# A change to a kernel

A Trainium2 kernel in raw Bass. Each change is traced through the code before it is run; then its result is given, and at the end why.

## The inputs

From the reference program:

~~~python
D_MODEL = 2048
BATCH = 1
SEQ = 256
DEPTH = 1
GRID_W = 64
NA_HEADS = 8
NA_HEAD_DIM = 128
NA_WIDTH = NA_HEADS * NA_HEAD_DIM
NA_MAX_ROWS = 8
NA_COLS = 16
S5_GROUP = 16
S5_GROUPS = 64
S5_WIDTH = S5_GROUP * S5_GROUPS
S5_STATE = 64
D_FF = 256 * (-(-8 * D_MODEL // (3 * 256)))
IN_COLS = 3 * NA_WIDTH + S5_WIDTH + 2 * D_MODEL
LN_EPS = 1e-5
DEEPNORM_ALPHA = (2.0 * DEPTH) ** 0.25
DEEPNORM_BETA = (8.0 * DEPTH) ** -0.25
kernel_name = "hybrid_natten_s5_gated_deepnorm"
_drawn_inputs = setup_inputs
def setup_inputs(seed: int = 0) -> dict:
    key = jax.random.key(seed)
    ks = jax.random.split(key, 32)
    f32 = jnp.float32
    L = DEPTH
    nrm = lambda k, shape, sc: jax.random.normal(k, shape, f32) * sc
    n = jnp.arange(S5_STATE, dtype=f32)
    return {
        "x": nrm(ks[0], (BATCH, SEQ, D_MODEL), 1.0),
        "w_in": nrm(ks[1], (L, D_MODEL, IN_COLS), D_MODEL ** -0.5),
        "b_gate": nrm(ks[2], (L, 2 * D_MODEL), 0.02),
        "na_rpb": nrm(ks[3], (L, NA_HEADS, 2 * NA_MAX_ROWS - 1, 2 * NA_COLS - 1), 0.1),
        "w_na_out": nrm(ks[4], (L, NA_WIDTH, D_MODEL), NA_WIDTH ** -0.5),
        "s5_a_re": -0.5 + nrm(ks[5], (L, 2, S5_GROUPS, S5_STATE), 0.01),
        "s5_a_im": math.pi * n + nrm(ks[6], (L, 2, S5_GROUPS, S5_STATE), 0.01),
        "s5_log_dt": jax.random.uniform(ks[7], (L, 2, S5_GROUPS), f32, math.log(1e-3), math.log(1e-1)),
        "s5_b_re": nrm(ks[8], (L, 2, S5_GROUPS, S5_STATE, S5_GROUP), (2 * S5_GROUP) ** -0.5),
        "s5_b_im": nrm(ks[9], (L, 2, S5_GROUPS, S5_STATE, S5_GROUP), (2 * S5_GROUP) ** -0.5),
        "s5_c_re": nrm(ks[10], (L, 2, S5_GROUPS, S5_GROUP, S5_STATE), (2 * S5_STATE) ** -0.5),
        "s5_c_im": nrm(ks[11], (L, 2, S5_GROUPS, S5_GROUP, S5_STATE), (2 * S5_STATE) ** -0.5),
        "s5_d": nrm(ks[12], (L, S5_GROUPS, S5_GROUP), 1.0),
        "w_glu": nrm(ks[13], (L, S5_WIDTH, S5_WIDTH), S5_WIDTH ** -0.5),
        "b_glu": nrm(ks[14], (L, S5_WIDTH), 0.02),
        "w_s5_out": nrm(ks[15], (L, S5_WIDTH, D_MODEL), S5_WIDTH ** -0.5),
        "w_out": nrm(ks[16], (L, D_MODEL, D_MODEL), DEEPNORM_BETA * D_MODEL ** -0.5),
        "ln1_g": 1.0 + nrm(ks[17], (L, D_MODEL), 0.02),
        "ln1_b": nrm(ks[18], (L, D_MODEL), 0.02),
        "w_ffn_gate": nrm(ks[19], (L, D_MODEL, D_FF), D_MODEL ** -0.5),
        "w_ffn_up": nrm(ks[20], (L, D_MODEL, D_FF), D_MODEL ** -0.5),
        "w_ffn_down": nrm(ks[21], (L, D_FF, D_MODEL), DEEPNORM_BETA * D_FF ** -0.5),
        "ln2_g": 1.0 + nrm(ks[22], (L, D_MODEL), 0.02),
        "ln2_b": nrm(ks[23], (L, D_MODEL), 0.02),
    }
def setup_inputs(seed=0):
    import zlib
    import numpy as np
    out = dict(_drawn_inputs(seed))
    spreads = {}
    factors = {'b_gate': 52.792,
     'na_rpb': 8.0,
     's5_a_re': 64.0,
     's5_a_im': 60.592,
     's5_log_dt': 62.0,
     's5_b_re': 64.0,
     's5_b_im': 64.0,
     's5_c_re': 64.0,
     's5_c_im': 64.0,
     'b_glu': 56.612,
     'ln1_g': 2.712,
     'ln1_b': 2.726,
     'ln2_g': 8.015,
     'ln2_b': 8.153}
    for name, (base, spread) in spreads.items():
        noise = np.random.default_rng([zlib.crc32(name.encode()), seed]).standard_normal(out[name].shape)
        drawn = base * np.exp(spread * noise) if base else spread * noise
        out[name] = __import__('jax').numpy.asarray(drawn.astype(out[name].dtype))
    for name, factor in factors.items():
        out[name] = (out[name] * factor).astype(out[name].dtype)
    return out
~~~

## The kernel

This version passes the check below. Parts that the changes do not touch are left out, as marked.

~~~python
from contextlib import ExitStack
import numpy as np
import concourse.bass as bass
from concourse import mybir
F32 = mybir.dt.float32
F32R = mybir.dt.float32r
I32 = mybir.dt.int32
ALU = mybir.AluOpType
ACT = mybir.ActivationFunctionType
AX = mybir.AxisListType
P = 128
T = 256
TT = T // P
D = 2048
KD = D // P
HEADS = 8
DH = 128
GRID_W = 64
ROWS = T // GRID_W
# ... lines 20 to 22 left out
SW = 1024
KS = SW // P
GROUPS = 64
# ... lines 26 to 40 left out
TILES = 8
Q = 4
NB = T // Q
AT, BT = 4, 8
BASE = 2 * AT + 2 * BT
O_AC, O_AS, O_BC, O_BS = 0, AT, 2 * AT, 2 * AT + BT
TOK = np.arange(T).reshape(NB, Q).T.reshape(-1)
# ... lines 48 to 54 left out
H_WO = H_S5O + KD
H_FF = H_WO + 4 * (KD // 2)
# ... lines 57 to 79 left out
def build(nc, wstream, xT, xtok, bc_rows, params, bias, cols, lnrows, out):
    ctx = ExitStack()
    with ctx:
# ... lines 83 to 85 left out
        def sem(name):
            return ctx.enter_context(nc.semaphore(name))
# ... lines 88 to 94 left out
        lnm = at("lnm", [P, TT, 8], F32, 73.375)
# ... lines 96 to 102 left out
        scratch = at("scratch", [P, 32, GROUPS], F32, 74)
        sq = at("sq", [P, 2, GROUPS], F32, 82)
# ... lines 105 to 109 left out
        ef = at("ef", [P, 4, TILES, NB], F32, 168)
# ... lines 111 to 113 left out
        kp = at("kp", [P, 2, Q, GROUPS], F32, 186)
        lp = at("lp", [P, 2, Q, GROUPS], F32, 188)
        r4 = at("r4", [P, GROUPS], F32, 190)
        base = at("base", [P, GROUPS, BASE], F32, 190.25)
        pt = at("pt", [P, 4, 256], F32, 196.25)
        pb = at("pb", [P, 512], F32, 128)
# ... lines 120 to 122 left out
        bcn = at("bcn", [P, 2, 2, 2, TILES, 16], F32, 202.25)
# ... lines 124 to 126 left out
        S = at("S", [P, TT, T], F32, 216.25)
# ... lines 128 to 131 left out
        hp = at("hp", [P, TT, D], F32, 162)
# ... lines 133 to 136 left out
        mrow = at("mrow", [P, TT, P], F32, 206.25)
# ... lines 138 to 140 left out
        ps = [ctx.enter_context(nc.psum_tensor(f"bank{i}", [P, 512], F32)) for i in range(8)]
        VB, YB, AB, WB = 3, 5, 6, 7
        u_dram = nc.dram_tensor("u_dram", [P, KS, T], F32, kind="Internal").ap()
# ... lines 144 to 147 left out
        uv_copied, loop_copied, res_added = sem("uv_copied"), sem("loop_copied"), sem("res_added")
# ... lines 149 to 151 left out
        col_landed, par_landed = sem("col_landed"), sem("par_landed")
        const_step = sem("const_step")
        par_step, angles_ready, par_done, tab_step = sem("par_step"), sem("angles_ready"), sem("par_done"), sem("tab_step")
        zeroed = sem("zeroed")
# ... lines 156 to 161 stand in the diff
        w_round, w_evac = sem("w_round"), sem("w_evac")
        v_staged = [sem("v_staged0"), sem("v_staged1")]
        bias_staged = [sem("bias_staged0"), sem("bias_staged1")]
        v_ready, v_read = sem("v_ready"), sem("v_read")
        tab_prod, tab_ready, e_mirror, e_ready, r_ready = (sem(n) for n in ("tab_prod", "tab_ready", "e_mirror", "e_ready", "r_ready"))
        w_formed, z_scanned, p_formed, s_ready = (sem(n) for n in ("w_formed", "z_scanned", "p_formed", "s_ready"))
# ... lines 168 to 173 left out
        glu_sig, glu_y, glu_hi, glu_lo = (sem(n) for n in ("glu_sig", "glu_y", "glu_hi", "glu_lo"))
        so_gated, mix_ready, mix_hi, mix_lo = sem("so_gated"), sem("mix_ready"), sem("mix_hi"), sem("mix_lo")
# ... lines 176 to 182 stand in the diff
        in_cross, x_cross, x_summed = sem("in_cross"), sem("x_cross"), sem("x_summed")
        g_cross, g_summed, u_cross, u_summed = (sem(n) for n in ("g_cross", "g_summed", "u_cross", "u_summed"))
        ln2_norm, ln2_gain, ln2_mul = sem("ln2_norm"), sem("ln2_gain"), sem("ln2_mul")
        ln2_turned, mrow_ready, ln2_row, ones_ready, warm_ready = (
            sem(n) for n in ("ln2_turned", "mrow_ready", "ln2_row", "ones_ready", "warm_ready"))
# ... lines 188 to 222 left out
        def _(sp):
# ... lines 224 to 232 left out
            def stage_bc(f):
                sp.dma_start(bcn[:, f % 2, :, :, :, :].rearrange("p b r t n -> p (b r t n)"), bc_rows[:, f, :]
                             ).then_inc(bc_staged[f % 2], 16)
# ... lines 236 to 304 left out
            sp.dma_start(lnrow[:, 1, 1536:D], lnrows[3:4, 1536:D].to_broadcast([P, 512])).then_inc(ln2_landed, 16)
# ... lines 306 to 311 left out
            for i in LN2_STORES:
# ... lines 313 to 317 left out
                sp.dma_start(out[t * P:(t + 1) * P, b], hp[:, t, b]).then_inc(stored, 16)
            sp.wait_ge(stored, 16 * len(LN2_STORES))
        @block.gpsimd
        def _(pool):
# ... lines 322 to 329 left out
            pool.memset(lnm[:, :, 7:8], 1.0).then_inc(ones_ready, 1)
# ... lines 331 to 353 left out
            ac, as_ = base[:, :, O_AC:O_AC + AT], base[:, :, O_AS:O_AS + AT]
            bc, bs = base[:, :, O_BC:O_BC + BT], base[:, :, O_BS:O_BS + BT]
            step(pool.memset(bc[:, :, 0:1], 1.0))
            step(pool.memset(bs[:, :, 0:1], 0.0))
            pool.wait_ge(angles_ready, 1)
            square(*(scratch[:, i, :].rearrange("p (g o) -> p g o", o=1) for i in (13, 14)))
# ... lines 360 to 366 left out
                cmul(bc[:, :, n:2 * n], bs[:, :, n:2 * n], bc[:, :, 0:n], bs[:, :, 0:n], n)
            def a_rows():
# ... lines 369 to 414 stand in the diff
                v, b = hp[:, n // 4, n % 4 * 512:n % 4 * 512 + 512], slice(n % 4 * 512, n % 4 * 512 + 512)
                pool.wait_ge(mid_ready, 2 * n + 2)
# ... lines 417 to 421 left out
            for n, i in enumerate(LN2_POOL):
                v, b = hp[:, i // 4, i % 4 * 512:i % 4 * 512 + 512], slice(i % 4 * 512, i % 4 * 512 + 512)
# ... lines 424 to 428 left out
        def _(act):
            def split_hi(m, c):
# ... lines 431 to 433 left out
                act.activation(whi[:, c % SPL, :], raw[:, c % RAW, :], ACT.Copy).then_inc(hi_ready, 1)
            def store_v(b):
                act.wait_ge(uv_copied, KS + 2 * b + 2)
                act.dma_start(v_dram[:, 512 * b:512 * b + 512].rearrange("(t p) n -> p t n", p=P), vout[:, :, :]
                              ).then_inc(v_stored[b], 16)
            def spread_b(f):
                act.wait_ge(b_formed, 2 * f + 2)
# ... lines 441 to 444 left out
                for g in range(2):
                    h = slice(64 * g, 64 * g + 64)
                    act.activation(bp[h, :, :, :, 16 * g:16 * g + 16].rearrange("p r t j n -> p (r t j) n"),
                                   pt[h, :, :].rearrange("p a (m n) -> p (a m) n", n=16), ACT.Copy).then_inc(b_spread, 1)
            def spread_c(f):
                act.wait_ge(c_formed, 2 * f + 2)
                if f == 0:
                    act.wait_ge(zeroed, 3)
                if f >= 2:
                    act.wait_ge(y_done, 2 * f - 2)
                for g in range(2):
                    h = slice(64 * g, 64 * g + 64)
                    act.activation(cp[h, f % 2, :, :, 1:Q + 1, 16 * g:16 * g + 16].rearrange("p r t j n -> p (r t) j n"),
                                   mt[h, :, :, :].rearrange("p i a (t j n) -> p (i a t) j n", j=Q, n=16), ACT.Copy
                                   ).then_inc(c_spread, 1)
            def form_c0(f):
                act.wait_ge(bc_staged[f % 2], 16 * (f // 2) + 16)
# ... lines 462 to 465 left out
                for g in range(2):
                    h = slice(64 * g, 64 * g + 64)
                    act.activation(cp[h, f % 2, :, :, 0, 16 * g:16 * g + 16].rearrange("p r t n -> p (r t) n"),
                                   bcn[h, f % 2, 1, :, :, :].rearrange("p r t n -> p (r t) n"), ACT.Copy).then_inc(c0_ready, 1)
            def decay_row(f):
# ... lines 471 to 475 left out
                act.activation(rr[:, :, 1:NB], r4[:, TILES * f:TILES * f + TILES].rearrange("p (t o) -> p t o", o=1)
                               .to_broadcast([P, TILES, NB - 1]), ACT.Copy).then_inc(r_ready, 1)
            def mirror(f):
                h = NB // 2
                act.wait_ge(tab_ready, 2 * f + 2)
                act.activation(ef[:, 0, :, 0:h], ef[:, 0, :, NB - 1:h - 1:-1], ACT.Copy).then_inc(e_mirror, 1)
                act.activation(ef[:, 2, :, 0:h], ef[:, 2, :, NB - 1:h - 1:-1], ACT.Copy, scale=-1.0).then_inc(e_mirror, 1)
                act.wait_ge(e_mirror, 2 * f + 2)
                act.activation(ef[:, 1::2, :, :].rearrange("p e t n -> p e (t n)"),
                               ef[:, 2:3, :, :].rearrange("p e t n -> p e (t n)").to_broadcast([P, 2, TILES * NB]), ACT.Copy,
                               scale=-1.0).then_inc(e_ready, 1)
            def keep_wb(f, g):
# ... lines 488 to 490 left out
                act.activation(wb[:, g % 2, 4 * (g // 2):4 * (g // 2) + 4, :].rearrange("p t n -> p (t n)"), ps[WB][:, :],
                               ACT.Copy).then_inc(w_evac, 1)
            def keep_lags(f):
# ... lines 494 to 496 left out
                act.activation(lags[:, :, :].rearrange("p m n -> p (m n)"), ps[WB][:, 0:224], ACT.Copy).then_inc(w_evac, 1)
# ... lines 498 to 501 left out
            def cross_in(t, c):
                act.wait_ge(w_used, c + 1)
                act.activation(u[:, t, :], ps[bank_of(N_U + t)][:, T:2 * T], ACT.Copy).then_inc(in_cross, 1)
            act.dma_start(scratch[:, 0:3, :], params).then_inc(par_landed, 16)
            for i in range(XP):
                act.wait_ge(x_landed[i], 16)
                act.activation(act16[:, 2 * i:2 * i + 2, 0, :], xraw[:, 2 * i:2 * i + 2, :], ACT.Copy).then_inc(x_hi, 1)
                if i < 2:
                    act.wait_ge(raw_landed[0] if i else half_landed, 16)
                    act.activation(whi[:, 0, 512 * i:512 * i + 512], raw[:, 0, 512 * i:512 * i + 512], ACT.Copy
                                   ).then_inc(hi_ready if i else half_hi, 1)
                elif i in X_TO_W and X_TO_W[i] < 3:
                    split_hi(0, X_TO_W[i])
            for c in range(3, H_LOOP):
# ... lines 516 to 520 left out
                    act.wait_ge(uv_copied, t + 1)
                    act.dma_start(u_dram[:, t, :], u[:, t, :]).then_inc(u_stored, 16)
                if c == 14:
# ... lines 524 to 533 stand in the diff
                    mirror(0)
                if c == 31:
                    keep_lags(0)
# ... lines 537 to 544 left out
            def softmax_norm(f):
                act.wait_ge(sum_inv, f + 1)
                for t in range(TT):
                    act.activation(S[:, t, :], S[:, t, :], ACT.Copy, scale=sm[:, 3, t:t + 1]).then_inc(p_ready, 1)
# ... lines 549 to 553 left out
            def pt_copy(f):
# ... lines 555 to 557 left out
                act.activation(PT[:, :, :].rearrange("p t n -> p (t n)"), ps[AB][:, :], ACT.Copy).then_inc(pt_ready, 1)
            def attn_hi(f):
                act.wait_ge(pv_done, f + 1)
                act.activation(act8a[:, f, 0, :], ps[AB][:, 0:T], ACT.Copy).then_inc(att_hi, 1)
            def loop_copy(f, o):
# ... lines 563 to 565 left out
                act.activation(loop_home(f, o), ps[bank_of(N_LOOP + o)][:, T:2 * T], ACT.Copy).then_inc(loop_cross, 1)
            for f in range(HEADS):
                for j in range(PER_F):
# ... lines 569 to 578 left out
                    if f == 0:
                        if j == 1:
                            act.wait_ge(w_used, H_V + 16)
                            act.wait_ge(v_stored[0], 16)
                            for t in range(TT):
                                act.activation(vout[:, t, :], ps[bank_of(N_V + 2 + t)][:, :], ACT.Copy).then_inc(uv_copied, 1)
# ... lines 585 to 656 left out
            def glu_split(t):
                act.wait_ge(glu_y, t + 1)
                act.activation(act8b[:, t, 0, :], u[:, t, :], ACT.Copy).then_inc(glu_hi, 1)
            def mix_split(t):
                act.wait_ge(mix_ready, t + 1)
                act.activation(act16[:, t, 0, :], ga[:, t, :], ACT.Copy).then_inc(mix_hi, 1)
            for j in range(8):
                split_hi(0, H_GLU + j)
                t = 8 + j
                act.activation(ga[:, t, :], ga[:, t, :], ACT.Sigmoid, bias=col[:, t:t + 1]).then_inc(ga_sig, 1)
# ... lines 667 to 672 left out
            for j in range(8):
# ... lines 674 to 685 left out
                for t in (2 * j, 2 * j + 1):
                    act.activation(gs[:, t, :], gs[:, t, :], ACT.Sigmoid, bias=col[:, 16 + t:17 + t]).then_inc(gs_sig, 1)
# ... lines 688 to 698 left out
            def load_sqrt(e):
                if e > 0:
                    act.wait_ge(sqrt_loaded, e)
                act.activation(lnm[:, 0, 5:6], eps1[:, :], ACT.Sqrt).then_inc(sqrt_loaded, 1)
            def mid_split_hi(n, b):
                act.wait_ge(mid_ready, n + 1)
                act.activation(mid[:, bass.ds(n, 1), 0, :], ev2[:, b:b + 1, :], ACT.Copy).then_inc(mid_hi, 1)
            def cross_gate(m, i, b, c):
                act.wait_ge(w_used, 12 * m + (H_FF + c + 1))
                act.activation(gsum[:, b, :], ps[bank_of(N_FF + 2 * i)][:, T:2 * T], ACT.Copy).then_inc(g_cross, 1)
            def cross_up(n, i, b, used):
# ... lines 710 to 712 left out
                act.activation(usum[:, b, :], ps[bank_of(N_FF + (2 * i + 1) % 6)][:, T:2 * T], ACT.Copy).then_inc(u_cross, 1)
# ... lines 714 to 718 left out
            for c in range(3):
                split_hi(0, H_FF + c)
            act.wait_ge(const_step, 2)
# ... lines 722 to 727 stand in the diff
                if g >= 2:
                    act.wait_ge(hT_lo, g - 1)
                act.activation(hT[:, g % 2, 0, :], ps[4 + g % 2][:, 0:T], ACT.Identity, scale=col[:, 40 + t:41 + t],
                               bias=col[:, 56 + t:57 + t]).then_inc(hT_f32, 1)
# ... lines 732 to 737 stand in the diff
                split_hi(0, H_FF + c)
                if c == 6:
                    cross_gate(0, 0, 0, 4)
                if c == 7:
                    gate(0, 0, 0)
                    cross_up(0, 0, 0, H_FF + 6)
# ... lines 744 to 746 left out
                if c == 9:
                    gate(1, 1, 1)
                    cross_up(1, 1, 1, H_FF + 8)
# ... lines 750 to 781 left out
            load_sqrt(1)
            act.wait_ge(ln_step, 2)
# ... lines 784 to 794 stand in the diff
                dve.wait_ge(hi_ready, 12 * m + (c + 1))
                dve.tensor_tensor(wlo[:, c % SPL, :], raw[:, c % RAW, :], whi[:, c % SPL, :].bitcast(F32), ALU.subtract
                                  ).then_inc(lo_ready, 1)
            def low(o, full, hi, s):
                dve.tensor_tensor(o, full, hi.bitcast(F32), ALU.subtract).then_inc(s, 1)
# ... lines 800 to 804 left out
            (ARE, AIM, DT, X, Y, NI, RR, EM, EX, H1, H2, SH, CH, CY, SY, KR, KI, T0, T1, T2, P0, P1) = (
                scratch[:, i, :] for i in range(22))
# ... lines 807 to 812 left out
            def reduce_exp(v):
                ts(T0, v, -87.0, 88.5, ALU.max, ALU.min)
                ts(NI, T0, 1.4426950408889634, MAGIC, ALU.mult, ALU.add)
                ts(NI, NI, MAGIC, None, ALU.subtract)
                stt(RR, NI, -LN2_HI, T0, ALU.mult, ALU.add)
                stt(RR, NI, -LN2_LO, RR, ALU.mult, ALU.add)
            def exp_poly(part):
                if part == 0:
                    ts(P0, RR, EXP_C[-1], None, ALU.mult)
                for c in EXP_C[-2:1:-1] if part == 0 else EXP_C[1::-1]:
                    stt(P0, P0, c, RR, ALU.add, ALU.mult)
                if part == 1:
                    stt(P0, P0, 1.0, RR, ALU.add, ALU.mult)
# ... lines 826 to 832 left out
            def angles():
                ts(NI, Y, 1.0 / (2 * np.pi), MAGIC, ALU.mult, ALU.add)
                ts(NI, NI, MAGIC, None, ALU.subtract)
                for c in TWO_PI:
                    stt(Y, NI, -c, Y, ALU.mult, ALU.add)
                ts(H1, Y, 0.5, None, ALU.mult)
                tt(H2, H1, H1, ALU.mult)
            def sines():
                ts(P0, H2, SIN_C[-1], None, ALU.mult)
                for c in SIN_C[-2::-1]:
                    stt(P0, P0, c, H2, ALU.add, ALU.mult)
                stt(SH, P0, 1.0, H1, ALU.add, ALU.mult)
            def cosines():
                ts(P0, H2, COS_C[-1], None, ALU.mult)
                for c in COS_C[-2::-1]:
                    stt(P0, P0, c, H2, ALU.add, ALU.mult)
                ts(CH, P0, 1.0, None, ALU.add)
            def whole_angles():
                stt(SY, SH, 2.0, CH, ALU.mult, ALU.mult)
                stt(P1, SH, -2.0, SH, ALU.mult, ALU.mult)
                ts(CY, P1, 1.0, None, ALU.add)
                dve.tensor_copy(T0, CY).then_inc(angles_ready, 1)
            pair = lambda i: scratch[:, i:i + 2, :]
            both_ways = lambda v, n: v.rearrange("p (r o) g -> p r o g", o=1).to_broadcast([P, 2, n, GROUPS])
            prods = lambda n: (scratch[:, 17 + i * 2 * n:17 + (i + 1) * 2 * n, :].rearrange("p (r n) g -> p r n g", r=2)
                               for i in range(2))
            def gains(part):
                if part == 0:
                    tt(lp[:, :, 0, :], pair(13), scratch[:, 8:9, :].to_broadcast([P, 2, GROUPS]), ALU.mult)
                    tt(H1, EM, CY, ALU.mult)
# ... lines 863 to 865 left out
                    tt(T2, T0, T1, ALU.add)
                    step(dve.reciprocal(T2, T2))
                else:
                    tt(pair(17), pair(9), pair(0), ALU.mult)
                    tt(pair(20), pair(9), scratch[:, 1::-1, :], ALU.mult)
                    tt(KR, T0, T1, ALU.add)
                    tt(KI, P0, P1, ALU.subtract)
                    tt(pair(15), pair(15), scratch[:, 19:20, :].to_broadcast([P, 2, GROUPS]), ALU.mult)
            def powers(part):
# ... lines 875 to 893 left out
                else:
                    a, b = prods(3)
                    d = part - 3
                    half = lambda v: v.rearrange("p n (f d q) -> p n f d q", d=2, q=4)[:, :, :, d, :]
# ... lines 898 to 903 left out
            def form_c(f, r):
                wide = lambda v: v.rearrange("p (t j n) -> p t j n", j=Q, n=16)
                lo, hi = (mt[:, i, :, :].rearrange("p a n -> p (a n)") for i in range(2))
                cr, ci = (bcn[:, f % 2, 1, i, :, :].rearrange("p t (o n) -> p t o n", o=1).to_broadcast([P, TILES, Q, 16])
                          for i in range(2))
                lr, li = (lp[:, i, :, TILES * f:TILES * f + TILES].rearrange("p j (t o) -> p t j o", o=1)
                          .to_broadcast([P, TILES, Q, 16]) for i in range(2))
                n = 4 * f + 2 * r
                if r == 0:
                    dve.wait_ge(bc_staged[f % 2], 16 * (f // 2) + 16)
                    if f >= 1:
                        dve.wait_ge(s_ready, 2 * f)
                    dve.tensor_tensor(wide(lo), cr, lr, ALU.mult).then_inc(c_prod, 1)
                    dve.tensor_tensor(wide(hi), ci, li, ALU.mult).then_inc(c_prod, 1)
                    dve.wait_ge(c_prod, n + 2)
                    dve.tensor_tensor(lo, lo, hi, ALU.subtract).then_inc(c_formed, 1)
                else:
                    dve.wait_ge(c_formed, 2 * f + 1)
                    dve.tensor_tensor(wide(hi), cr, li, ALU.mult).then_inc(c_prod, 1)
# ... lines 923 to 969 stand in the diff
                    powers(j - 15)
                elif j in (18, 19, 20):
                    powers(j - 16)
            dve.memset(S[:, :, :], 0.0).then_inc(warm_ready, 1)
            for i in range(XP):
                dve.wait_ge(x_hi, i + 1)
                low(act16[:, 2 * i:2 * i + 2, 1, :], xraw[:, 2 * i:2 * i + 2, :], act16[:, 2 * i:2 * i + 2, 0, :], x_lo)
                if i < 2:
# ... lines 978 to 986 stand in the diff
                split_lo(0, j)
                if j in U_EVAC:
# ... lines 989 to 991 left out
                parameters(j)
            for j in range(LAG, 16):
# ... lines 994 to 1002 stand in the diff
                        dve.tensor_copy(vout[:, t, :], ps[bank_of(N_V + t)][:, :]).then_inc(uv_copied, 1)
            swapped = lambda v: v[:, ::-1, :]
            def scan(f, d):
                i = 2 * f + d
                v = ps[VB + d][:, :].rearrange("p (c n) -> p c n", c=2)
                e = ef[:, :, 4 * d:4 * d + 4, :].rearrange("p e t n -> p e (t n)")
                z = sb[:, d, :, :]
                dve.wait_ge(c_spread, 2 * f + 2)
                if i > 0:
                    dve.wait_ge(s_ready, i)
                dve.wait_ge(e_ready, f + 1)
                dve.wait_ge(v_ready, i + 1)
                dve.tensor_tensor(mt[:, 0, :, :], v, e[:, 0:1, :].to_broadcast([P, 2, 4 * NB]), ALU.mult).then_inc(v_read, 1)
# ... lines 1016 to 1025 left out
            def turn_back(f, d):
# ... lines 1027 to 1030 left out
                dve.tensor_tensor(mt[:, 0, :, :], z, e[:, 0:1, :].to_broadcast([P, 2, 4 * NB]), ALU.mult).then_inc(p_formed, 1)
                dve.tensor_tensor(mt[:, 1, :, :], swapped(z), e[:, 2:4, :], ALU.mult).then_inc(p_formed, 1)
                dve.wait_ge(p_formed, 2 * i + 2)
                dve.tensor_tensor(z, mt[:, 0, :, :], mt[:, 1, :, :], ALU.add).then_inc(s_ready, 1)
# ... lines 1035 to 1060 left out
            for f in range(HEADS):
                for j in range(PER_F):
# ... lines 1063 to 1068 stand in the diff
                        turn_back(f, j // 2 - 1)
                    if j == (10 if f < HEADS - 1 else 8):
# ... lines 1071 to 1075 left out
                    if f + 1 < KS and j in (5, 7):
# ... lines 1077 to 1150 left out
            def residual(n, h, t, b):
# ... lines 1152 to 1156 left out
                dve.scalar_tensor_tensor(out=v, in0=v, scalar=ALPHA, in1=ps[bank_of(n)][:, :], op0=ALU.mult, op1=ALU.add
                                         ).then_inc(res_added, 1)
# ... lines 1159 to 1164 left out
            def moments():
                dve.wait_ge(stat_ready, 8)
                for t in range(TT):
                    dve.bn_aggr(lnm[:, t, 0:2], stats[:, t, :, :].rearrange("p a b -> p (a b)")).then_inc(var_ready, 1)
                dve.wait_ge(var_ready, TT)
                dve.wait_ge(sd_ready, 1)
                dve.reciprocal(lnm[:, :, 2:3], lnm[:, :, 4:5]).then_inc(ln_step, 1)
                dve.wait_ge(ln_step, 1)
                dve.scalar_tensor_tensor(out=lnm[:, :, 3:4], in0=lnm[:, :, 0:1], scalar=-1.0, in1=lnm[:, :, 2:3],
                                         op0=ALU.mult, op1=ALU.mult).then_inc(ln_step, 1)
                dve.wait_ge(ln_step, 2)
            def variance(t):
                dve.wait_ge(stat_ready, 15 + t)
                dve.bn_aggr(lnm[:, t, 0:2], stats[:, t, :, :].rearrange("p a b -> p (a b)")).then_inc(var_ready, 1)
            def scale_shift(t):
                dve.wait_ge(sd_ready, 2 + t)
                dve.reciprocal(lnm[:, t, 2:3], lnm[:, t, 4:5]).then_inc(ln_step, 1)
                dve.wait_ge(ln_step, 3 + 2 * t)
                dve.scalar_tensor_tensor(out=lnm[:, t, 6:7], in0=lnm[:, t, 0:1], scalar=-1.0, in1=lnm[:, t, 2:3],
                                         op0=ALU.mult, op1=ALU.mult).then_inc(ln_step, 1)
            for j in range(32):
                split_lo(0, H_WO + j)
# ... lines 1187 to 1192 left out
                if j % 8 == 1 and j > 8:
                    for t in range(TT):
                        b = j // 8 - 1
                        residual(N_WO + 2 * b + t, H_WO + 8 * b + 7, t, b)
            split_lo(0, H_FF)
            for t in range(TT):
# ... lines 1199 to 1207 stand in the diff
                if g > 1:
                    dve.wait_ge(hT_lo, g - 1)
                dve.tensor_scalar(hT[:, g % 2, 1, :], ps[6 + g % 2][:, 0:T], col[:, 40 + t:41 + t], col[:, 56 + t:57 + t],
                                  ALU.mult, ALU.add).then_inc(hT_odd, 1)
# ... lines 1212 to 1215 left out
            for g in range(8):
                if g < 7:
                    gain_odd(g + 1)
                dve.wait_ge(hT_hi, g + 1)
# ... lines 1220 to 1229 stand in the diff
                        split_lo(m, H_FF + 4 * i + q)
                        if q == 1:
# ... lines 1232 to 1297 left out
        def _(pe):
# ... lines 1299 to 1311 left out
            def prod_b(c, act, k0, banks, start, stop, rows_apart=False):
                s = c % SPL
                for n in range(2 * TT):
                    t, i = (n // 2, n % 2) if rows_apart else (n % 2, n // 2)
                    hi, lo = (w[:, s, i * 512:(i + 1) * 512] for w in (whi, wlo))
# ... lines 1317 to 1333 left out
            def keep_busy(bank, count):
                for i in range(count):
                    pe.matmul(bank[:, 0:T], S[:, 0, 0:P], S[:, 0, :], start=True, stop=True)
# ... lines 1337 to 1385 left out
            def s5_out(f, d):
# ... lines 1387 to 1397 left out
                for j in range(Q):
                    for r in range(2):
                        for q in range(4):
                            s = sb[:, d, r, q * NB:q * NB + NB - 1]
                            lo = j * NB + (0 if d else 1)
# ... lines 1403 to 1473 left out
            for j in range(24):
# ... lines 1475 to 1477 left out
                if j == 3:
                    pe.wait_ge(v_read, 4 * KS)
                if j == 5:
                    pe.wait_ge(w_evac, W_ROUNDS * KS)
# ... lines 1482 to 1485 left out
            for j in range(KD):
                wait_bank(N_S5O + j)
                wait_split(0, H_S5O + j)
                if j == 0:
                    pe.wait_ge(glu_lo, KS)
                prod_w(0, H_S5O + j, act8b, 0, 8, ps[bank_of(N_S5O + j)], True, True)
            for j in range(32):
# ... lines 1493 to 1496 left out
                wait_split(0, H_WO + j)
                if j < 8:
# ... lines 1499 to 1505 stand in the diff
                    pe.wait_ge(hT_f32, g - 1)
                    pe.wait_ge(hT_odd, g - 1)
                for e in range(2):
                    for t in range(TT):
                        mm = pe.transpose(ps[4 + 2 * e + g % 2][:, t * P:(t + 1) * P],
                                          hp[:, t, (2 * g + e) * P:(2 * g + e + 1) * P], ident[:, :])
# ... lines 1512 to 1517 left out
            pe.wait_ge(res_added, 6)
            keep_busy(ps[0], 9)
            for g in range(3):
                h_rows(g)
            for c, (o, h) in enumerate(FF_ORDER):
                if h == 0:
                    wait_bank(N_FF + o)
                wait_split(0, H_FF + c)
# ... lines 1526 to 1529 left out
            def ff(m, count=3):
                for i in range(count):
                    for q in range(4):
# ... lines 1533 to 1535 left out
                        wait_split(m, H_FF + 4 * i + q)
                        prod_w(m, H_FF + 4 * i + q, act16, 8 * (q % 2), 8, ps[bank_of(n)], q % 2 == 0, q % 2 == 1)
# ... lines 1538 to 1550 left out
                       j == 4 * (KF // 2) - 1)
            def turn_shift(t):
                pe.wait_ge(ln_step, 4 + 2 * t)
# ... lines 1554 to 1561 stand in the diff
                    turn_shift(1)
                pe.wait_ge(mrow_ready, t + 1)
                pe.matmul(ps[LN2_BANKS[n]][:, :], mrow[0:2, t, :], lnrow[0:2, 1, b], start=True, stop=True).then_inc(ln2_row, 1)
def kernel(**inputs):
# ... lines 1566 to 1595 left out
    bias = np.full((HEADS, 2, GRID_W, TT, ROWS, GRID_W), -1e30, np.float32)
# ... lines 1597 to 1602 left out
    bias = bias.transpose(0, 3, 1, 2, 4, 5).reshape(HEADS, T, T)[:, TOK][:, :, TOK]
    bias = bias.reshape(HEADS, TT, P, T).transpose(0, 2, 1, 3).reshape(HEADS, P, TT * T)
# ... lines 1605 to 1618 left out
~~~

## The check

Each version is built for the chip and then run in the instruction-level simulator with its race detector on. The run must end, and the outputs must be finite and agree with the reference within bounds. A version can fail by a data race, a semaphore race, a deadlock, NaN or inf, wrong values, a read of memory that it has not written, or a refusal by the build. The simulator fills memory that was never written with NaN and refuses most reads of bytes that still belong to an earlier tile.

## Change 1, to the kernel above

~~~diff
--- before.py
+++ after.py
@@ -156,6 +156,7 @@
         v_stored = [sem("v_stored0"), sem("v_stored1")]
         u_stored, u4_staged = sem("u_stored"), [sem("u4_staged0"), sem("u4_staged1")]
         bc_staged = [sem("bc_staged0"), sem("bc_staged1")]
+        base_ready = sem("base_ready")
         bp_prod, b_formed, b_spread = sem("bp_prod"), sem("b_formed"), sem("b_spread")
         c_prod, c_formed, c_spread, c0_ready = sem("c_prod"), sem("c_formed"), sem("c_spread"), sem("c0_ready")
         lags_kept, lags_stored, tb_staged = sem("lags_kept"), sem("lags_stored"), sem("tb_staged")
@@ -176,7 +177,7 @@
         xtok_landed, ln1_landed, ln2_landed = sem("xtok_landed"), sem("ln1_landed"), sem("ln2_landed")
         stat_ready, sqrt_loaded, var_ready, sd_ready, ln_step, norm_ready = (
             sem(n) for n in ("stat_ready", "sqrt_loaded", "var_ready", "sd_ready", "ln_step", "norm_ready"))
-        hT_odd = sem("hT_odd")
+        hT_odd, norm_second = sem("hT_odd"), sem("norm_second")
         hT_psum, hT_f32, hT_hi, hT_lo, h_step = (sem(n) for n in ("hT_psum", "hT_f32", "hT_hi", "hT_lo", "h_step"))
         g_silu, mid_ready, mid_hi, mid_lo = (sem(n) for n in ("g_silu", "mid_ready", "mid_hi", "mid_lo"))
         loop_cross = sem("loop_cross")
@@ -369,46 +370,8 @@
                 for n in (1, 2):
                     square(*q1)
                     cmul(ac[:, :, n:2 * n], as_[:, :, n:2 * n], ac[:, :, 0:n], as_[:, :, 0:n], n)
-            def form_b(f):
-                wide = lambda v: v.rearrange("p (t n m) -> p t n m", n=Q, m=16)
-                lo, hi = (pt[:, 2 * i:2 * i + 2, :].rearrange("p a n -> p (a n)") for i in range(2))
-                br, bi = (bcn[:, f % 2, 0, r, :, :].rearrange("p t (o n) -> p t o n", o=1).to_broadcast([P, TILES, Q, 16])
-                          for r in range(2))
-                kr, ki = (kp[:, r, :, TILES * f:TILES * f + TILES].rearrange("p j (t o) -> p t j o", o=1)
-                          .to_broadcast([P, TILES, Q, 16]) for r in range(2))
-                pool.wait_ge(bc_staged[f % 2], 16 * (f // 2) + 16)
-                pool.wait_ge(tab_ready, 2 * f)
-                pool.tensor_tensor(wide(lo), br, kr, ALU.mult).then_inc(bp_prod, 1)
-                pool.tensor_tensor(wide(hi), bi, ki, ALU.mult).then_inc(bp_prod, 1)
-                pool.wait_ge(bp_prod, 4 * f + 2)
-                pool.tensor_tensor(lo, lo, hi, ALU.add).then_inc(b_formed, 1)
-                pool.wait_ge(b_formed, 2 * f + 1)
-                pool.tensor_tensor(wide(hi), br, ki, ALU.mult).then_inc(bp_prod, 1)
-                pool.tensor_tensor(wide(pb[:, :]), bi, kr, ALU.mult).then_inc(bp_prod, 1)
-                pool.wait_ge(bp_prod, 4 * f + 4)
-                pool.tensor_tensor(hi, hi, pb[:, :], ALU.subtract).then_inc(b_formed, 1)
-            def table(f):
-                t = [pt[:, i, :].rearrange("p (t a b) -> p t a b", a=AT, b=BT) for i in range(4)]
-                rows = base[:, TILES * f:TILES * f + TILES, :]
-                a_c, a_s = (rows[:, :, o:o + AT].rearrange("p t (a o) -> p t a o", o=1).to_broadcast([P, TILES, AT, BT])
-                            for o in (O_AC, O_AS))
-                b_c, b_s = (rows[:, :, o:o + BT].rearrange("p t (o b) -> p t o b", o=1).to_broadcast([P, TILES, AT, BT])
-                            for o in (O_BC, O_BS))
-                pool.wait_ge(b_formed, 2 * f + 2)
-                pool.wait_ge(b_spread, 2 * f + 2)
-                for i, (a, b) in enumerate(((a_c, b_c), (a_s, b_s), (a_s, b_c), (a_c, b_s))):
-                    pool.tensor_tensor(t[i], a, b, ALU.mult).then_inc(tab_prod, 1)
-                pool.wait_ge(tab_prod, 4 * f + 4)
-                if f > 0:
-                    pool.wait_ge(s_ready, 2 * f)
-                half = [pt[:, i, :].rearrange("p (t n) -> p t n", t=TILES) for i in range(4)]
-                pool.tensor_tensor(ef[:, 0, :, NB // 2:NB], half[0], half[1], ALU.subtract).then_inc(tab_ready, 1)
-                pool.tensor_tensor(ef[:, 2, :, NB // 2:NB], half[2], half[3], ALU.add).then_inc(tab_ready, 1)
             a_rows()
-            for f in range(KS):
-                table(f)
-                if f + 1 < KS:
-                    form_b(f + 1)
+            pool.memset(sq[:, 0, :], 0.0).then_inc(base_ready, 1)
             pool.wait_ge(ln1_landed, 32)
             pool.wait_ge(hT_psum, 8)
             for n in range(8):
@@ -524,10 +487,10 @@
                     form_c0(0)
                 if c == 24:
                     spread_b(0)
-                if c == 26:
-                    spread_c(0)
                 if c in (27, 28, 29, 30):
                     keep_wb(0, c - 27)
+                if c == 29:
+                    spread_c(0)
                 if c == 28:
                     decay_row(0)
                 if c == 30:
@@ -722,6 +685,12 @@
             load_sqrt(0)
             act.wait_ge(var_ready, 2)
             act.activation(lnm[:, :, 4:5], lnm[:, :, 1:2], ACT.Sqrt, bias=eps1[:, :]).then_inc(sd_ready, 1)
+            def normalise_second(b):
+                v = hp[:, 1, b * 512:(b + 1) * 512]
+                act.activation(v, v, ACT.Identity, scale=lnm[:, 1, 2:3], bias=lnm[:, 1, 3:4]).then_inc(norm_second, 1)
+            act.wait_ge(ln_step, 2)
+            normalise_second(0)
+            normalise_second(1)
             for g in range(8):
                 t = 2 * g
                 act.wait_ge(hT_psum, g + 1)
@@ -732,6 +701,8 @@
                 act.wait_ge(hT_f32, g + 1)
                 act.wait_ge(hT_odd, g + 1)
                 act.activation(act16[:, 2 * g:2 * g + 2, 0, :], hT[:, g % 2, :, :], ACT.Copy).then_inc(hT_hi, 1)
+                if g < 2:
+                    normalise_second(2 + g)
                 if g == 5:
                     split_hi(0, H_FF + 3)
             for c in range(4, 12):
@@ -784,11 +755,12 @@
             for t in range(TT):
                 act.wait_ge(var_ready, 3 + t)
                 act.activation(lnm[:, t, 4:5], lnm[:, t, 1:2], ACT.Sqrt, bias=eps1[:, :]).then_inc(sd_ready, 1)
+            for t in range(TT):
+                act.wait_ge(ln2_turned, t + 1)
+                act.activation(mrow[0:2, t, :], ps[4][0:2, t * P:(t + 1) * P], ACT.Copy).then_inc(mrow_ready, 1)
                 act.wait_ge(ln_step, 4 + 2 * t)
                 v = hp[:, t, 1536:D]
                 act.activation(v, v, ACT.Identity, scale=lnm[:, t, 2:3], bias=lnm[:, t, 6:7]).then_inc(ln2_norm, 1)
-                act.wait_ge(ln2_turned, t + 1)
-                act.activation(mrow[0:2, t, :], ps[4][0:2, t * P:(t + 1) * P], ACT.Copy).then_inc(mrow_ready, 1)
         @block.vector
         def _(dve):
             def split_lo(m, c):
@@ -923,47 +895,71 @@
                     dve.tensor_tensor(wide(mc[:, :]), ci, lr, ALU.mult).then_inc(c_prod, 1)
                     dve.wait_ge(c_prod, n + 2)
                     dve.tensor_tensor(hi, hi, mc[:, :], ALU.add).then_inc(c_formed, 1)
-            def form_b0(r):
+            def form_b(f, r):
                 wide = lambda v: v.rearrange("p (t n m) -> p t n m", n=Q, m=16)
                 lo, hi = (pt[:, 2 * i:2 * i + 2, :].rearrange("p a n -> p (a n)") for i in range(2))
-                br, bi = (bcn[:, 0, 0, i, :, :].rearrange("p t (o n) -> p t o n", o=1).to_broadcast([P, TILES, Q, 16])
+                br, bi = (bcn[:, f % 2, 0, i, :, :].rearrange("p t (o n) -> p t o n", o=1).to_broadcast([P, TILES, Q, 16])
                           for i in range(2))
-                kr, ki = (kp[:, i, :, 0:TILES].rearrange("p j (t o) -> p t j o", o=1)
+                kr, ki = (kp[:, i, :, TILES * f:TILES * f + TILES].rearrange("p j (t o) -> p t j o", o=1)
                           .to_broadcast([P, TILES, Q, 16]) for i in range(2))
                 if r == 0:
-                    dve.wait_ge(bc_staged[0], 16)
+                    dve.wait_ge(bc_staged[f % 2], 16 * (f // 2) + 16)
+                    if f > 0:
+                        dve.wait_ge(tab_ready, 2 * f)
                     dve.tensor_tensor(wide(lo), br, kr, ALU.mult).then_inc(bp_prod, 1)
                     dve.tensor_tensor(wide(hi), bi, ki, ALU.mult).then_inc(bp_prod, 1)
-                    dve.wait_ge(bp_prod, 2)
+                    dve.wait_ge(bp_prod, 4 * f + 2)
                     dve.tensor_tensor(lo, lo, hi, ALU.add).then_inc(b_formed, 1)
                 else:
-                    dve.wait_ge(b_formed, 1)
+                    dve.wait_ge(b_formed, 2 * f + 1)
                     dve.tensor_tensor(wide(hi), br, ki, ALU.mult).then_inc(bp_prod, 1)
                     dve.tensor_tensor(wide(pb[:, :]), bi, kr, ALU.mult).then_inc(bp_prod, 1)
-                    dve.wait_ge(bp_prod, 4)
+                    dve.wait_ge(bp_prod, 4 * f + 4)
                     dve.tensor_tensor(hi, hi, pb[:, :], ALU.subtract).then_inc(b_formed, 1)
+            def table(f):
+                t = [pt[:, i, :].rearrange("p (t a b) -> p t a b", a=AT, b=BT) for i in range(4)]
+                rows = base[:, TILES * f:TILES * f + TILES, :]
+                a_c, a_s = (rows[:, :, o:o + AT].rearrange("p t (a o) -> p t a o", o=1).to_broadcast([P, TILES, AT, BT])
+                            for o in (O_AC, O_AS))
+                b_c, b_s = (rows[:, :, o:o + BT].rearrange("p t (o b) -> p t o b", o=1).to_broadcast([P, TILES, AT, BT])
+                            for o in (O_BC, O_BS))
+                if f == 0:
+                    dve.wait_ge(base_ready, 1)
+                dve.wait_ge(b_spread, 2 * f + 2)
+                for i, (a, b) in enumerate(((a_c, b_c), (a_s, b_s), (a_s, b_c), (a_c, b_s))):
+                    dve.tensor_tensor(t[i], a, b, ALU.mult).then_inc(tab_prod, 1)
+                dve.wait_ge(tab_prod, 4 * f + 4)
+                if f > 0:
+                    dve.wait_ge(s_ready, 2 * f)
+                half = [pt[:, i, :].rearrange("p (t n) -> p t n", t=TILES) for i in range(4)]
+                dve.tensor_tensor(ef[:, 0, :, NB // 2:NB], half[0], half[1], ALU.subtract).then_inc(tab_ready, 1)
+                dve.tensor_tensor(ef[:, 2, :, NB // 2:NB], half[2], half[3], ALU.add).then_inc(tab_ready, 1)
             def parameters(j):
                 if j == 3:
+                    dve.wait_ge(par_landed, 16)
+                    reduce_exp(DT)
+                elif j == 4:
                     exp_poly(0)
                     exp_poly(1)
-                elif j == 4:
+                elif j == 5:
                     exp_out(None, DT)
                     tt(X, ARE, DT, ALU.mult)
                     tt(Y, AIM, DT, ALU.mult)
-                elif j == 5:
+                elif j == 6:
+                    angles()
+                elif j == 7:
+                    sines()
+                elif j == 8:
+                    cosines()
+                elif j == 9:
+                    whole_angles()
+                elif j == 10:
                     reduce_exp(X)
-                elif j in (6, 7):
-                    exp_poly(j - 6)
-                elif j == 8:
+                elif j == 11:
+                    exp_poly(0)
+                elif j == 12:
+                    exp_poly(1)
                     exp_out(EM, EX)
-                elif j == 9:
-                    angles()
-                elif j == 10:
-                    sines()
-                elif j == 11:
-                    cosines()
-                elif j == 12:
-                    whole_angles()
                 elif j in (13, 14):
                     gains(j - 13)
                 elif j in (15, 16):
@@ -978,9 +974,6 @@
                     b = slice(512 * i, 512 * i + 512)
                     dve.wait_ge(hi_ready if i else half_hi, 1)
                     low(wlo[:, 0, b], raw[:, 0, b], whi[:, 0, b], lo_ready if i else half_lo)
-                    if i == 0:
-                        dve.wait_ge(par_landed, 16)
-                        reduce_exp(DT)
                 elif i in X_TO_W and X_TO_W[i] < 3:
                     split_lo(0, X_TO_W[i])
             for j in range(3, H_V + LAG):
@@ -994,9 +987,13 @@
                 split_lo(0, H_V + j)
                 parameters(H_V + j)
                 if j in (5, 6):
-                    form_b0(j - 5)
+                    form_b(0, j - 5)
                 if j in (7, 9):
                     form_c(0, (j - 7) // 2)
+                if j == 12:
+                    table(0)
+                if j == 15:
+                    form_b(1, 0)
                 if j == 8 + LAG:
                     dve.wait_ge(w_used, H_V + 8)
                     for t in range(TT):
@@ -1063,6 +1060,12 @@
                     split_lo(0, H_LOOP + PER_F * f + j)
                     if j == 4 and f > 0:
                         attn_low(f - 1)
+                    if j == 0 and f + 1 < KS:
+                        form_b(f + 1, 1)
+                    if j == 9 and f + 1 < KS:
+                        table(f + 1)
+                    if j == 11 and f + 2 < KS:
+                        form_b(f + 2, 0)
                     if j in (1, 3):
                         scan(f, j // 2)
                     if j in (2, 4):
@@ -1199,9 +1202,8 @@
                 residual(N_WO + 6 + t, H_WO + 31, t, 3)
             moments()
             def normalise(b):
-                for t in range(TT):
-                    v = hp[:, t, b * 512:(b + 1) * 512]
-                    dve.tensor_scalar(v, v, lnm[:, t, 2:3], lnm[:, t, 3:4], ALU.mult, ALU.add).then_inc(norm_ready, 1)
+                v = hp[:, 0, b * 512:(b + 1) * 512]
+                dve.tensor_scalar(v, v, lnm[:, 0, 2:3], lnm[:, 0, 3:4], ALU.mult, ALU.add).then_inc(norm_ready, 1)
             def gain_odd(g):
                 t = 2 * g + 1
                 dve.wait_ge(hT_psum, g + 1)
@@ -1220,10 +1222,8 @@
                 low(act16[:, 2 * g:2 * g + 2, 1, :], hT[:, g % 2, :, :], act16[:, 2 * g:2 * g + 2, 0, :], hT_lo)
                 if g == 0:
                     normalise(3)
-                if g in (1, 3):
-                    split_lo(0, H_FF + 1 + g // 2)
-                if g == 5:
-                    split_lo(0, H_FF + 3)
+                if g in (3, 4, 6):
+                    split_lo(0, H_FF + 1 + (g - 2) // 2)
             def ff(m, p, count=3):
                 for i in range(count):
                     for q in range(4):
@@ -1499,7 +1499,8 @@
                     pe.wait_ge(mix_lo, 2 * j + 2)
                 prod_b(H_WO + j, act16, 2 * (j % 8), [ps[bank_of(n)], ps[bank_of(n + 1)]], j % 8 == 0, j % 8 == 7, j == 31)
             def h_rows(g):
-                pe.wait_ge(norm_ready, 2 * (g // 2) + 2)
+                pe.wait_ge(norm_ready, g // 2 + 1)
+                pe.wait_ge(norm_second, g // 2 + 1)
                 if g < 2:
                     pe.wait_ge(res_added, 8)
                 else:
@@ -1554,8 +1555,10 @@
                 pe.transpose(ps[4][0:2, t * P:(t + 1) * P], lnm[:, t, 6:8], ident[:, :]).then_inc(ln2_turned, 1)
             pe.wait_ge(ones_ready, 1)
             pe.wait_ge(ln2_landed, 48)
-            pe.wait_ge(res_added, 15)
+            pe.wait_ge(res_added, 14)
+            keep_busy(ps[3], 4)
             turn_shift(0)
+            keep_busy(ps[3], 1)
             for n, i in enumerate(LN2_DVE):
                 t, b = i // 4, slice(i % 4 * 512, i % 4 * 512 + 512)
                 if n == 2:
~~~

### Trace

1. Hunks in order.
- Semaphores `base_ready` and `norm_second` are added.
- Pool loses `form_b`/`table` and gains `pool.memset(sq[:, 0, :], 0.0)` with `base_ready`.
- ACT prologue: `spread_c(0)` moves from c=26 to c=29.
- ACT LN1: `normalise_second(b)` takes `hp[:, 1]`.
- ACT LN2: both square roots come before either `mrow` copy, and each copy before its normalise.
- DVE: general `form_b(f, r)` and `table(f)` over `pt`, `pb`, `ef`, `base`; `parameters` is reordered.
- DVE placement: prologue j=5, 6, 12, 15; loop j=0, 9, 11. `normalise` covers t=0 only. The FF `split_lo` calls move to g=3, 4, 6.
- PE: `h_rows` waits on both norm semaphores; the tail waits `res_added` 14 and adds `keep_busy(ps[3], ...)`.

2. Parameter order. j=3 waits `par_landed` and writes T0, NI, RR. j=4 forms P0 from RR; j=5 writes DT, X, Y. j=6 to 9 run angles, sines, cosines and whole angles: Y gives H1 and H2, then SH, CH, SY, CY. j=10 to 12 redo NI, RR and P0 from X and end with `exp_out(EM, EX)`. H1, SH and CH are dead after j=9. `gains(0)` at j=13 reads CY and EX, both ready.
Does the early `angles_ready` expose the Pool read of `scratch` 13 and 14? The printed writers at j=10 to 12 touch T0, NI, RR, P0 and EM/EX, so the rows are disjoint. The temporaries of `exp_out` are left out.
T0 is written by the copy in `whole_angles` and next by `reduce_exp(X)`. Both are on DVE, whose queue the Trainium skill (the TensorE page's queue-depth notes) gives as strict FIFO; no read of T0 lies between them.

3. `form_b` counts. Each f adds 4 to `bp_prod` and 2 to `b_formed`, all now from DVE. f=0: waits are bp 2, b 1, bp 4. f=1: part 0 at prologue j=15 waits `tab_ready` 2, given by `table(0)` at j=12, then `bp_prod` 6. Part 1 at loop f=0, j=0 waits `b_formed` 3 and `bp_prod` 8.
Middle, f=3: j=0 is `form_b(4,1)`, j=9 `table(4)`, j=11 `form_b(5,0)` waiting `tab_ready` 10, which `table(4)` completes. Last: f=6 runs `form_b(7,1)` and `table(7)`; `f + 2 < KS` stops there.
Does j=11 exist? 8192 input columns by 2048 rows are 128 chunks of 128 by 1024; U and V take 32, leaving 96, or 12 per head. It does.

4. Buffer hazards. Does `form_b(f,0)` overwrite `pt` under the table's reads? `dve.wait_ge(tab_ready, 2 * f)` covers both combining instructions. Does `table` overwrite `pt` under ACT's spread? `dve.wait_ge(b_spread, 2 * f + 2)` closes it, and also implies that `b_formed` was reached. `pb` is rewritten only after `b_formed` 2f+1, later than the earlier subtract's increment.
`ef`: `table(f+1)` waits `s_ready` 2f+2. `turn_back` supplies two per head, indexed `j // 2 - 1`, so by j=4; at j=9 it is met. ACT's mirror reads of `ef` end before `e_ready`, which the scans waited for.

5. `base`: who writes before DVE reads? Pool, last in `a_rows`, then the memset's `base_ready`. The Trainium skill's GPSIMD page warns that successive Pool instructions are no barrier between cores; each core still takes its own share in order, and the memset completes only when all eight are done. Whether `step` also waits for the last `cmul` is in lines left out. `sq` lies at 82 to 82.5 and is Pool's squaring temporary; any later owner of that space is not printed.

6. Operands. `table` has three free dimensions with broadcasts, the same rank as the DVE `form_b0` it joins. All operands are fp32 SBUF tiles starting at partition 0, legal for VectorE. ACT's `normalise_second` takes `[P, 1]` scale and bias, legal.

7. Prologue deadlock check. DVE j=12 is c=28: `split_lo(28)` needs `hi_ready` 29, after ACT's `spread_b(0)` at c=24, so `b_spread` 2 is met. ACT `mirror(0)` at c=30 waits `tab_ready` 2, made at c=28. `spread_c(0)` at c=29 needs `form_c(0)` at j=7 and 9, c=23 and 25, and precedes `keep_lags(0)` at c=31. The PE waits on `c_spread` are left out, but the evacuations before `spread_c(0)` are the `wb` rounds 0 to 2.

8. Loop deadlock question: does DVE's j=9 wait for `spread_b(f+1)`, or ACT's `mirror(f+1)`, form a cycle? `table(f+1)` needs `b_spread`, which ACT can give once j=0 has formed B. If ACT mirrored before its j=9 split, DVE could not reach `table`. ACT's calls, and SP's position for `stage_bc(f+2)` needed at j=11, stand in omitted lines. No printed line shows a cycle; this stays an exposure.

9. LN1. ACT waits `ln_step` 2, which follows `stat_ready` 8 and hence all residuals, so `hp[:, 1]` is complete and both scalars written. DVE writes `hp[:, 0]`, disjoint. PE g=0 needs 1 and 1; g=2 needs 2 and 2; g=4 needs 3, given by ACT at g=0; g=6 needs 4, given at g=1. ACT at g=1 needs from other engines only `hT_psum` 2 and `hT_odd` 2. No cycle. Pool touches `hp` after `hT_psum` 8.

10. FF splits. g=3, 4, 6 give chunks 1, 2, 3 by `(g - 2) // 2` = 0, 1, 2. Chunk 3's high part is made by ACT at g=5, before DVE's g=6. Since `gain_odd(g+1)` comes first, chunk 1 needs `hT_psum` 5, chunk 2 needs 6, chunk 3 needs 8. PE issues rows 0 to 2, then the rest within lines 1526 to 1529, left out. Two rows per chunk (3, 4; 5, 6; 7) would satisfy all three, and the earlier placement already demanded row 4 before chunk 2 and row 6 before chunk 3. Such a pace passes; a slower pace for row 4 would hang.

11. LN2. ACT now needs `var_ready` 4 before `mrow` 0. `variance(1)` waits `stat_ready` 16, not a row product, so the square roots do not wait on PE by any printed line. `turn_shift(0)` needs `ln_step` 4, from `scale_shift(0)` after `sd_ready` 2. PE row t=0 needs `mrow_ready` 1, from ACT after `ln2_turned` 1. The normalise still waits `ln_step` 4+2t.

12. Tail PE. Does dropping 15 to 14 free bank 4 too soon? `turn_shift(0)` still waits `ln_step` 4, whose chain passes `stat_ready` 15. `keep_busy(ps[3], 4)` runs from 14 residuals, so bank 3 must not be one of the last two unread outputs; the bank map is left out. Any later `ps[3]` product is ordered on PE, whose matmuls complete in program order by the Trainium skill's TensorE page. `S` was written by `dve.memset(S[:, :, :], 0.0)` and read by the earlier `keep_busy(ps[0], 9)`.

13. Weighing. Counts, buffer hazards and LN1 ordering close on printed lines. Exposures, in the order met: the ACT and SP positions against j=9 and j=11 (a hang), the row pace against chunk 1 (a hang), then bank 3 in the tail (a race). None is shown to fail. The riskiest new access is `table` writing `ef` and `pt` on DVE, closed by `dve.wait_ge(b_spread, 2 * f + 2)` and `dve.wait_ge(s_ready, 2 * f)`. The forecast is a pass.

Verdict before the run: it passes the check (chance of passing: 77 in 100).

### Result

The version failed with a data race.

~~~text
RaceCondition: Single-core race (core 0)
WRITE(scratch_64) without proper synchronization with prior op WRITE(scratch_64) which is DVE instruction #65, but this WRITE is only synchronized with DVE instructions through #64.
Prior Instruction I-3177 : DVE TensorCopy wait:S[par_step]>=40 out=[dt.float32@scratch_64_set+1088:[[2048, 128], [1, 64]]] in=[dt.float32@scratch_64_set+832:[[2048, 128], [1, 64]]]  update:S[angles_ready]++1
Current Instruction I-3180 : DVE TensorScalarPtr out=[dt.float32@scratch_64_set+1088:[[2048, 128], [1, 64]]] in=[dt.float32@scratch_64_set+192:[[2048, 128], [1, 64]], -87, 88.5] op0=AluOpType.max reverse0=False op1=AluOpType.min reverse1=False apply_transpose=False is_tensor_scalar_addr=False is_scalar_tensor_tensor=False is_tensor_tensor_scan=False negate_second_output=False  update:S[par_step]++1
~~~

## Trying a fix

Both message lines name scratch. Instruction I-3177, the prior write, is `dve.tensor_copy(T0, CY)`: it reads offset 832, row 13, and writes offset 1088, row 17, which is T0. Its update goes to `angles_ready`. I-3180, the current write, reads offset 192, row 3 (X), with -87 and 88.5, and also writes row 17: the first line of `reduce_exp(X)`. It is synchronized only through DVE instruction 64; the copy is 65. The copy adds nothing to `par_step`, and no later `par_step` increment comes before I-3180, so no `par_step` wait covers it here, and queue order does not prove completion. The change put `reduce_exp(X)` at j == 10, directly behind `whole_angles()` at j == 9; before, it ran at j == 5. DVE must therefore wait for `angles_ready` before T0 is rewritten. Waiting there keeps Pool's signal and the new order. No other printed place shows the slip.

~~~diff
--- before.py
+++ after.py
@@ -955,4 +955,5 @@
                     whole_angles()
                 elif j == 10:
+                    dve.wait_ge(angles_ready, 1)
                     reduce_exp(X)
                 elif j == 11:
~~~

`angles_ready` is raised once, by the completed copy, so a wait for 1 orders the write of T0 behind it, and every later write of T0 too. The copy stands earlier in the same queue, so the wait cannot deadlock, and no count changes. The risk is a second fault hidden behind the first: the temporaries of `exp_out`, the order of Pool's steps before `base_ready`, the pace of the PE rows, or bank 3 in the tail, all partly in left-out lines. A pass is likelier than not. Chance of passing: 82 in 100.

The patched version passed the check.

The run confirms the T0 cause; the patched version was not run on a chip. The patch cures the fault: the wait counts the copy's own increment, so the rewrite of T0 comes after its completion. It gives up only issuing the next parameter block before that completion, and keeps the whole change. The left-out lines that the forecast named, such as the temporaries of `exp_out`, brought no failure in the check.

## Why change 1 failed

The rule behind the message: two DVE writes to one place need a wait or an explicit drain that covers the first; queue order does not count. Before the change, `gains(0)` followed the copy, and its `par_step` counts likely covered it before T0 was rewritten.

For a chip the case is unclear. The VectorE page measures stale read-after-write between adjacent operations, removed by one intervening operation; here `split_lo(0, j)` stands between. No chip run shown here settles the case of two writes.

The trace in hindsight. Step 2 went wrong. It found the exact pair, "T0 is written by the copy in `whole_angles` and next by `reduce_exp(X)`", and closed it with strict FIFO. FIFO issue was taken for a completed write. The VectorE page warns that even the DRAIN is not a data-visibility fence, and the code shows the convention: DVE parts wait on their own counts, as in `dve.wait_ge(c_prod, n + 2)`. The `.then_inc(angles_ready, 1)` showed that this copy raises another semaphore than the `par_step` chain. Step 13 carries the error on: its list of exposures leaves out T0, and it names `table` as the riskiest access.

In the passing kernel the printed lines `tt(lp[:, :, 0, :], ...)` and `tt(H1, EM, CY, ALU.mult)` of `gains(0)` stand before any printed write of T0.

The exposures of steps 8, 10 and 12 are faults the patched version does not show: it keeps those lines and passes.

To carry over. When raw Bass blocks on one engine other than TensorE are reordered, check each write whose increment goes to a semaphore other than the chain's own: the engine's next instruction to touch those bytes needs a wait or an explicit drain that covers it, and the engine's queue order does not serve.
